# A change to a kernel

A Trainium2 kernel in raw Bass. Each change is traced through the code before it is run; then its result is given, and at the end why.

## The inputs

From the reference program:

~~~python
D_MODEL = 2048
BATCH = 1
SEQ = 512
DEPTH = 1
DEC_BATCH = 1
DEC_SEQ = 64
PAST_LEN = 512
CHUNK = 64
HEAD_DIM = 64
N_HEADS_A = D_MODEL // (2 * HEAD_DIM)
N_KV_A = max(1, N_HEADS_A // 8)
Q_PER_KV = N_HEADS_A // N_KV_A
N_HEADS_B = D_MODEL // (2 * HEAD_DIM)
WINDOW = 128
WIN_CHUNKS = WINDOW // CHUNK
ROPE_THETA = 10000.0
D_FF = 4 * D_MODEL
D_PLE = 256
Q_BLOCK = 128
LN_EPS = 1e-5
ATTN_SCALE = HEAD_DIM ** -0.5
D_A = N_HEADS_A * HEAD_DIM
D_KV_A = N_KV_A * HEAD_DIM
D_B = N_HEADS_B * HEAD_DIM
D_MIX = D_A + D_B
D_IN = D_A + 2 * D_KV_A + 3 * D_B + N_HEADS_B
SPLITS = (D_A, D_A + D_KV_A, D_A + 2 * D_KV_A, D_A + 2 * D_KV_A + D_B,
          D_A + 2 * D_KV_A + 2 * D_B, D_A + 2 * D_KV_A + 3 * D_B)
DEEPNORM_ALPHA = (2.0 * DEPTH) ** 0.25
DEEPNORM_BETA = (8.0 * DEPTH) ** -0.25
kernel_name = "hybrid_swa_sink_fox_stream_step"
_drawn_inputs = setup_inputs
def setup_inputs(seed: int = 0) -> dict:
    key = jax.random.key(seed)
    ks = jax.random.split(key, 24)
    n = jax.random.normal
    f32 = jnp.float32
    swa_len = min(WINDOW, PAST_LEN)
    return {
        "x_prompt": n(ks[0], (BATCH, SEQ, D_MODEL), f32),
        "x_sample": n(ks[1], (DEC_BATCH, DEC_SEQ, D_MODEL), f32),
        "p_prompt": n(ks[2], (DEPTH, BATCH, SEQ, D_PLE), f32),
        "p_sample": n(ks[3], (DEPTH, DEC_BATCH, DEC_SEQ, D_PLE), f32),
        "cache_swa_k": n(ks[4], (DEPTH, DEC_BATCH, swa_len, N_KV_A, HEAD_DIM), f32),
        "cache_swa_v": n(ks[5], (DEPTH, DEC_BATCH, swa_len, N_KV_A, HEAD_DIM), f32),
        "cache_fox_k": n(ks[6], (DEPTH, DEC_BATCH, PAST_LEN, N_HEADS_B, HEAD_DIM), f32),
        "cache_fox_v": n(ks[7], (DEPTH, DEC_BATCH, PAST_LEN, N_HEADS_B, HEAD_DIM), f32),
        "cache_fox_logf": jax.nn.log_sigmoid(3.0 + n(ks[8], (DEPTH, DEC_BATCH, PAST_LEN, N_HEADS_B), f32)),
        "ln0_g": 1.0 + 0.02 * n(ks[9], (D_MODEL,), f32),
        "ln0_b": 0.02 * n(ks[10], (D_MODEL,), f32),
        "w_in": n(ks[11], (DEPTH, D_MODEL, D_IN), f32) * D_MODEL ** -0.5,
        "b_f": 3.0 + 0.5 * n(ks[12], (DEPTH, N_HEADS_B), f32),
        "sinks": n(ks[13], (DEPTH, N_HEADS_A), f32),
        "w_o": n(ks[14], (DEPTH, D_MIX, D_MODEL), f32) * (D_MIX ** -0.5 * DEEPNORM_BETA),
        "ln1_g": 1.0 + 0.02 * n(ks[15], (DEPTH, D_MODEL), f32),
        "ln1_b": 0.02 * n(ks[16], (DEPTH, D_MODEL), f32),
        "w_up": n(ks[17], (DEPTH, D_MODEL, D_FF), f32) * D_MODEL ** -0.5,
        "w_down": n(ks[18], (DEPTH, D_FF, D_MODEL), f32) * (D_FF ** -0.5 * DEEPNORM_BETA),
        "ln2_g": 1.0 + 0.02 * n(ks[19], (DEPTH, D_MODEL), f32),
        "ln2_b": 0.02 * n(ks[20], (DEPTH, D_MODEL), f32),
        "w_pg": n(ks[21], (DEPTH, D_MODEL, D_MODEL), f32) * D_MODEL ** -0.5,
        "b_pg": 0.02 * n(ks[22], (DEPTH, D_MODEL), f32),
        "w_pe": n(ks[23], (DEPTH, D_PLE, D_MODEL), f32) * D_PLE ** -0.5,
    }
def setup_inputs(seed=0):
    import zlib
    import numpy as np
    out = dict(_drawn_inputs(seed))
    spreads = {}
    factors = {'cache_fox_logf': 64.0,
     'ln0_g': 2.766,
     'sinks': 44.536,
     'ln1_g': 2.931,
     'ln1_b': 3.098,
     'ln2_g': 9.548,
     'ln2_b': 9.408,
     'b_pg': 64.0,
     'cache_fox_k': 3.13,
     'cache_fox_v': 4.035,
     'ln0_b': 4.527}
    for name, (base, spread) in spreads.items():
        noise = np.random.default_rng([zlib.crc32(name.encode()), seed]).standard_normal(out[name].shape)
        drawn = base * np.exp(spread * noise) if base else spread * noise
        out[name] = __import__('jax').numpy.asarray(drawn.astype(out[name].dtype))
    for name, factor in factors.items():
        out[name] = (out[name] * factor).astype(out[name].dtype)
    return out
~~~

## The kernel

This version passes the check below. Parts that the changes do not touch are left out, as marked.

~~~python
import concourse.bass as bass
from concourse import mybir
from contextlib import ExitStack
D = 2048
PROMPT, SAMPLE = 512, 64
TOK = PROMPT + SAMPLE
HALF = TOK // 2
KT = D // 128
PAST = 512
WIN = 128
PAD = 16
PAIRS = 8
# ... lines 13 to 15 left out
SCALE = 0.125
# ... lines 17 to 30 left out
T_O = T_FOX + 3 * PAIRS
# ... lines 32 to 63 left out
    return 7 * n + order(n).index(s)
def sums_needed(n, s):
# ... lines 66 to 73 stand in the diff
FIRST_SPLIT_AT = (11, 15)
FOX_SPLIT_AT = (0, 8, 16, 24, 32, 40)
FIRST_FOX_SPLIT_AT = (11, 13, 27, 29, 35, 43)
TURN_AT, ROTATE_AT, QUERY_HI_AT, QUERY_LO_AT = 2, 7, 10, 11
FOX_SLOTS = {5 + 3 * j: [j] for j in range(SLOTS)}
F_X, F_M, F_E, F_W, F_L, F_D, F_R, F_G = (TOK * k for k in range(2, 10))
F_SUM = F_G + TOK
F_ALL = TOK + PAST
F_HI = F_X
# ... lines 83 to 85 left out
F_C = F_NLO + F_ALL
F_ONE = F_C + PAST
# ... lines 88 to 94 stand in the diff
    return const if i is None else i * step + const
class Chain:
    def __init__(self, eng, sem):
        self.eng, self.sem, self.n, self.i, self.step, self.start = eng, sem, 0, None, 0, 0
# ... lines 99 to 102 left out
    def wait(self, back=0):
# ... lines 104 to 122 left out
def halves(ap):
    return ap.rearrange("p (a b) -> p a b", a=2)
# ... lines 125 to 129 left out
LN_PARTS = ((0, ROWS_0, 0, 3), (0, ROWS_0, 3, 5), (1, ROWS_1, 0, 3), (1, ROWS_1, 3, 6), (2, ROWS_0, 0, 5))
def ln_tokens(p):
    L, rows, a, b = LN_PARTS[p]
# ... lines 133 to 139 left out
def tokens_of(h):
    return slice(0, TOK) if h is None else slice(HALF * h, HALF * h + HALF)
def step_of(s):
    return (s % 2, s // 2)
# ... lines 144 to 156 stand in the diff
    AX = mybir.AxisListType.X
    outer = ExitStack()
    with outer:
        def sb(name, shape, dt=f32, scope=outer):
            return scope.enter_context(nc.sbuf_tensor(name, shape, dt))
        def sem(name):
            return outer.enter_context(nc.semaphore(name))
        ident_r = sb("ident_r", [128, 128], f32r)
        ident = ident_r.bitcast(f32)
# ... lines 166 to 174 left out
        w_lo = sb("w_lo", [128, RING, 1024], f32r, ring)
        spare = ExitStack()
# ... lines 177 to 183 stand in the diff
        spare.close()
        stage_r = sb("stage_r", [128, 7, HALF], f32r, spare)
        spare.close()
# ... lines 187 to 202 left out
        early = ExitStack()
        st = sb("st", [128, 2, TOK], f32, early)
# ... lines 205 to 215 stand in the diff
        sk2 = sb("sk2", [128, 2, TOK + WIN], f32r, swa)
        sv = sb("sv", [128, 6, 128], f32, swa)
# ... lines 218 to 224 left out
        rot = sb("rot", [128, TOK], f32, swa)
        rot2 = sb("rot2", [128, TOK], f32, swa)
        k_rot = sb("k_rot", [128, TOK], f32, swa)
        va_t = sb("va_t", [128, TOK], f32, swa)
        ck_t = sb("ck_t", [128, WIN], f32, swa)
# ... lines 230 to 237 stand in the diff
        k_t = sb("k_t", [128, TOK], f32, fox)
        c_t = sb("c_t", [128, PAST], f32, fox)
        fk1 = sb("fk1", [128, 2, TOK], f32r, fox)
        fk2 = sb("fk2", [128, 2, TOK], f32r, fox)
        fc1 = sb("fc1", [128, 2, PAST], f32r, fox)
        fc2 = sb("fc2", [128, 2, PAST], f32r, fox)
        fox.close()
        early.close()
# ... lines 246 to 277 left out
        misc = outer.enter_context(nc.psum_tensor("misc", [128, 2048], f32))
        scores_ps, turn_ps, out_ps = misc[:, 0:1024], misc[:, 1024:1536], misc[:, 1536:2048]
# ... lines 280 to 288 left out
        def ln_bank(p, what):
# ... lines 290 to 292 left out
            first = (1024, 0)[what] + 512 * (p % 2)
# ... lines 294 to 305 left out
        masks = sem("masks")
        zeroed_p, zeroed_v = sem("zeroed_p"), sem("zeroed_v")
# ... lines 308 to 318 left out
        op_act, op_dve, op_pool = sem("op_act"), sem("op_dve"), sem("op_pool")
        va_ready, va_turned, sv_ready = sem("va_ready"), sem("va_turned"), sem("sv_ready")
        kv_out = sem("kv_out")
        f_exp, f_arg, f_log, f_w, f_sum, f_hi, f_rows, f_saved = (sem(n) for n in (
            "f_exp", "f_arg", "f_log", "f_w", "f_sum", "f_hi", "f_rows", "f_saved"))
        clogf_landed = sem("clogf_landed")
        scored = sem("scored")
        negmax = sem("negmax")
        exp_done = sem("exp_done")
        sinks_set = sem("sinks_set")
        normed = sem("normed")
        turned = sem("turned")
        turn_out = sem("turn_out")
        weighed = sem("weighed")
        out_free = sem("out_free")
        v_ready, v_turned, fv_ready = sem("v_ready"), sem("v_turned"), sem("fv_ready")
        k_ready = sem("k_ready")
        v_out, k_out, forget_rows = sem("v_out"), sem("k_out"), sem("forget_rows")
# ... lines 337 to 355 left out
        OP_KV = 4
        OP_FOX_A = OP_KV + 2 * PAIRS
        OP_FOX_P = OP_KV
        def wait_freed(eng, n, i=None, dn=0):
            k, count = freed(n)
            eng.wait_ge(tile_free[k], lin(count, i, dn // 2))
        def token_count(tt):
# ... lines 363 to 373 stand in the diff
            m, ups = n // 2 + 1, (UPS + 1 - n % 2) // 2
            return 16 * m if n < UPS else 16 * ups + 64 * (m - ups)
# ... lines 376 to 393 left out
            return x[:, 0:7, HALF:TOK]
        def late_staging(v, part):
# ... lines 396 to 402 stand in the diff
        @block.sync
        def _(sp):
            sp.dma_start(ident_f[:, :], t["ident"]).then_inc(ident_landed, 16)
# ... lines 406 to 409 left out
            def fetch(u, s):
                sp.wait_ge(w_split, u + 1)
                unit = t["w"][u:u + 1] if isinstance(u, int) else t["w"][bass.ds(u, 1)]
# ... lines 413 to 418 left out
            def quadrant(n, q):
                dst = raw[n % 2][q]
                if n < UPS:
                    v = n + FIRST_PAIR
                    u = U_MLP - 8 + 16 * (v // 2) + 4 * (v % 2) + q
                    sp.dma_start(dst[:, :], t["w"][u:u + 1].rearrange("o p c -> p (o c)")).then_inc(raw_landed[n % 2][q], 16)
# ... lines 425 to 459 left out
        def _(pe):
# ... lines 461 to 583 left out
            def product(g):
                n, s = batch_of(g)
                dst, slot = bank_of(n, s), g % 3
# ... lines 587 to 618 left out
            def ln_turn(start, stop):
                pe.wait_ge(ident_landed, 16)
                for i in range(start, stop):
                    q, tt = stat_group(i)
                    first, n = ROWS_0[tt]
# ... lines 624 to 635 left out
            def ln_sums(p):
                pe.wait_ge(last_s1 if p == 2 else ln_s1, 1 if p == 2 else 1 + KT)
                pe.wait_ge(last_s2 if p == 2 else ln_s2, 1 if p == 2 else 1 + KT)
                L, rows, a, b = LN_PARTS[p]
# ... lines 640 to 644 left out
            def ln_broadcast(p, eye):
                L, rows, a, b = LN_PARTS[p]
                for what in range(2):
                    pe.wait_ge((ln_var, ln_rstd)[what], p + 1)
                    for tt in range(a, b):
                        first, n = rows[tt][0] - rows[a][0], rows[tt][1]
# ... lines 651 to 654 left out
            def attend(kind, j, pair, i=None, dp=0):
                g0, dg = STEPS * pair, STEPS * dp
                q1, k1, k2 = (sq1, sk1, sk2) if kind == "swa" else (fq1, fk1, fk2)
                p, pt = (s_p, s_pt) if kind == "swa" else (f_p, f_pt)
                if j < STEPS:
                    head, qt = step_of(j)
                    if j == 0:
                        pe.wait_ge(out_free, lin(2 * pair + 1, i, 2 * dp))
# ... lines 663 to 670 stand in the diff
                        qb = q1 if kind == "swa" else fq2
                        nc.tensor.matmul(dst, q1[:, head, lhs], ka[:, head, key:key + width], start=True, stop=False)
                        last = nc.tensor.matmul(dst, qb[:, head, lhs], kb[:, head, key:key + width], start=False,
                                                stop=mask is None)
                        if mask is not None:
                            m, mw = mask
# ... lines 677 to 682 stand in the diff
                        if qt == 0:
                            ins = score(at, 128, k1, k2, 0, (win_r[:, 128:256], 128))
# ... lines 685 to 698 stand in the diff
                    head, qt = step_of(s)
                    pe.wait_ge(normed, lin(g0 + s + 1, i, dg))
                    pe.wait_ge(turn_out, lin(g0 + s + 1, i, dg))
# ... lines 702 to 743 stand in the diff
                    nc.tensor.transpose(scores_ps[:, 128 * k:128 * k + 128], src[:, 128 * k:128 * k + 128], ident[:, :])
                return nc.tensor.transpose(scores_ps[0:64, 512:640], src[:, 512:576], ident[:, :])
# ... lines 746 to 753 left out
            def swa_between(c, pair, i=None, dp=0):
                if pair:
                    swa_rest(c, pair - 1, i, dp)
                if c == SWA_FIRST:
                    pe.wait_ge(op_dve, lin(OP_KV + 2 * pair + 2, i, 2 * dp))
                if c >= SWA_FIRST:
                    attend("swa", SWA_SLOTS[c], pair, i, dp)
            def swa_rest(c, pair, i=None, dp=0):
                if SWA_SLOTS.get(KT + c, SLOTS) < SLOTS:
                    attend("swa", SWA_SLOTS[KT + c], pair, i, dp)
            def swa_keys_ready():
                pe.wait_ge(op_dve, OP_KV)
# ... lines 766 to 772 stand in the diff
                    pe.wait_ge(va_out, 1)
                    turn_values(va_t).then_inc(va_turned, 1)
# ... lines 775 to 781 left out
            def fox_between(c, q, i=None, dp=0, slots=FOX_SLOTS):
                pair = PAIRS + q
                if c == 2:
                    wait_freed(pe, T_FOX + 3 * q, i, 3 * dp)
                    pe.wait_ge(exp_done, lin(STEPS * pair + 2, i, STEPS * dp))
                    pe.wait_ge(out_free, lin(2 * pair + 1, i, 2 * dp))
                    turn_values(v_t).then_inc(v_turned, 1)
                if c == min(slots):
                    pe.wait_ge(fv_ready, lin(2 * q + 2, i, 2 * dp))
                    pe.wait_ge(op_dve, lin(OP_FOX_A + 6 * q + 6, i, 6 * dp))
                    pe.wait_ge(op_pool, lin(OP_FOX_P + 6 * q + 6, i, 6 * dp))
                    pe.wait_ge(forget_rows, lin(96 * q + 96, i, 96 * dp))
                    pe.wait_ge(zeroed_p, ZERO_ALL)
# ... lines 795 to 872 left out
        def _(act):
            def copy(out, in_, scale=1.0, func=ACT.Copy):
                return nc.scalar.activation(out, in_, func, scale=scale)
            def split(u, i, du):
# ... lines 877 to 880 left out
                copy(w_hi[:, ring_slot(u), :], w_raw[:, ring_slot(u), :]).then_inc(w_hi_done, 1)
# ... lines 882 to 886 left out
            def ln_root(p):
                L, rows, a, b = LN_PARTS[p]
# ... lines 889 to 892 left out
            def ln_mean(p):
                act.wait_ge(ln_spread, 2 * p + 1)
                a, b = ln_tokens(p)
                copy(MEANS[LN_PARTS[p][0]][:, a:b], ln_bank(p, 0)).then_inc(ln_mu, 1)
            def ln_apply_halves(L, u, between):
                for c, h in half_order():
# ... lines 899 to 907 left out
                    copy(x_hi[:, c, at], acc[:, c, at]).then_inc(half_hi if half else x_hi_done, 1)
                    if L == 0 and half:
                        ahead.upto(u + min(1 + c // 2, 3))
            def ln_apply(L, gen, u, first=0, last=KT):
                for c in range(first, last):
# ... lines 913 to 919 left out
                    copy(x_hi[:, c, :], acc[:, c, :]).then_inc(x_hi_done, 1)
            def attend(kind, j, pair, i=None, dp=0):
                g0, dg = STEPS * pair, STEPS * dp
                p, pt = (s_p, s_pt) if kind == "swa" else (f_p, f_pt)
                if j < STEPS:
                    head, qt = step_of(j)
                    act.wait_ge(negmax, lin(g0 + j + 1, i, dg))
                    act.wait_ge(turned, lin(g0 + 2 + max(0, j - 3), i, dg))
                    at, width = span(kind, j)
                    s = j % 3
                    nc.scalar.activation(p[:, j % 4, 0:width], scores_ps[:, at:at + width], ACT.Exp,
                                         bias=stat[:, s, 0:1], scale=1.0, accum_out=stat[:, s, 1:2]).then_inc(exp_done, 1)
                if 3 <= j <= STEPS + 2:
                    s = j - 3
                    head, qt = step_of(s)
# ... lines 935 to 954 stand in the diff
            act.dma_start(cols[:, :], t["cols"]).then_inc(cols_landed, 16)
            FURTHER = ((cos_t[:, :], "cos"), (sin_t[:, :], "sin"), (win_f[:, :], "win"), (tri_f[:, :], "tri"), (sinks[:, :], "sinks"),
                       (bf[:, :], "bf"), (ck_t[:, :], "swa_ck"), (cv_t[:, :], "swa_cv_t"), (sv[:, 5, :], "swa_cv"))
# ... lines 958 to 962 left out
            def second_first(c, h):
# ... lines 964 to 967 left out
                if h is None:
                    for dst, name in FURTHER[c - LEAD::KT - LEAD]:
                        act.dma_start(dst, t[name]).then_inc(consts, 16)
            act.wait_ge(cols_landed, 16)
            ln_apply_halves(0, U_KV, second_first)
# ... lines 973 to 978 stand in the diff
                copy(dst[64:128, 1, n[0]:n[1]], src[64:128, :], SCALE if dst is sq1 else 1.0).then_inc(op_act, 1)
            window(sk1, ck_t, (CACHE_COL, CACHE_COL + WIN))
            act.wait_ge(tile_done, 1)
            copy(halves(z_t[:, :]), tile_ps(T_KV)).then_inc(z_ready, 1)
            act.wait_ge(tile_done, 2)
            copy(halves(va_t[:, :]), tile_ps(T_KV + 1)).then_inc(va_out, 1)
            ahead.upto(U_KV + 9)
            def query_tile(att, i=None, dp=0):
                act.wait_ge(tile_done, lin(T_QA + att + 1, i, dp))
                act.wait_ge(turned_z, lin(5 * att + 5, i, 5 * dp))
                copy(halves(z_t[:, :]), tile_ps(T_QA + att)).then_inc(z_ready, 1)
# ... lines 990 to 995 left out
            copy(sv[:, 0:4, :], scores_ps[:, 0:512].rearrange("p (a b) -> p a b", a=4)).then_inc(sv_ready, 1)
            copy(sv[0:64, 4, :], scores_ps[0:64, 512:640]).then_inc(sv_ready, 1)
# ... lines 998 to 1004 left out
            def gates(k):
                if k == 39:
                    act.wait_ge(f_sum, 1)
                    copy(f_tmp.bitcast(f32r)[:, F_HI:F_HI + TOK + PAST], f_tmp[:, F_SUM:F_SUM + TOK + PAST]).then_inc(f_hi, 1)
            def swa_part(c, att, i=None, dp=0):
# ... lines 1010 to 1013 left out
                if c == QUERY_HI_AT and att:
                    act.wait_ge(rot_ready, lin(att + 2, i, dp))
                    act.wait_ge(scored, lin(STEPS * att, i, STEPS * dp))
                    window(sq1, rot, (0, TOK))
                if c in SWA_SLOTS:
                    attend("swa", SWA_SLOTS[c], att, i, dp)
            def swa_pair(q, att, i=None, dp=0):
                for c in range(KT):
# ... lines 1022 to 1034 left out
            def own(dst, src, n, scale=1.0):
                copy(dst[0:64, 0, 0:n], src[0], scale).then_inc(op_act, 1)
                copy(dst[64:128, 1, 0:n], src[1], scale).then_inc(op_act, 1)
# ... lines 1038 to 1045 stand in the diff
                copy(fv[0:64, 4, :], scores_ps[0:64, 512:640]).then_inc(fv_ready, 1)
            def operand_high(c):
                if c < 8:
                    act.wait_ge(units_begun, 3 + U_O)
                else:
                    act.wait_ge(tile_done, T_O)
                act.wait_ge(out_free, 1 + 2 * (c + 1))
                copy(x_hi[:, c, :], acc[:, c, :]).then_inc(x_hi_done, 1)
            def fox_pair(q, att, i=None, dp=0):
                for c in range(3 * KT):
# ... lines 1056 to 1062 left out
                    if att is not None:
                        if c == 0:
                            fox_queries(att, i, dp)
                        if c == 2:
                            fox_values(att, i, dp)
                        for j in FOX_SLOTS.get(c, ()) if c != 46 else (SLOTS,):
                            attend("fox", j, PAIRS + att, i, dp)
                    if q is not None:
                        if c == 17:
                            act.wait_ge(tile_done, lin(T_FOX + 3 * q + 1, i, 3 * dp))
                            if q:
                                act.wait_ge(v_out, lin(16 * q, i, 16 * dp))
                            copy(halves(v_t[:, :]), tile_ps(T_FOX + 3 * q)).then_inc(tile_free[(T_FOX + 3 * q) % 2], 1)
                        if c == 33:
# ... lines 1077 to 1079 left out
                            copy(halves(k_t[:, :]), tile_ps(T_FOX + 3 * q + 1))\
# ... lines 1081 to 1097 left out
            for k in range(KT):
                if k % 4 == 0:
                    ahead.upto(U_O + k // 4 + 2)
                if k == 2:
                    fox_values(7)
                if LAST_READY + k < KT - 1:
                    operand_high(LAST_READY + k)
                for j in LAST_SLOTS.get(k, ()):
                    attend("fox", j, 2 * PAIRS - 1)
            attend("fox", SLOTS, 2 * PAIRS - 1)
# ... lines 1108 to 1125 left out
            def temps_hi(k):
                act.wait_ge(temp_made, 4 * k + 4)
                copy(t_r[:, k, :, 0, :], t_f[:, k, :, 1, :]).then_inc(temp_hi, 1)
# ... lines 1129 to 1132 left out
            def operand_hi(g):
# ... lines 1134 to 1138 left out
                copy(o_hi[g % 3][:, :], raw[n % 2][SOURCE[s]][:, :]).then_inc(op_hi_done, 1)
            def take(n, s):
# ... lines 1141 to 1146 left out
                copy(hidden_blk(n)[:, k, :], bank_of(n, s)).then_inc(evac[s], 1)
# ... lines 1148 to 1296 left out
        def _(dve):
# ... lines 1298 to 1331 left out
            def ln_spreads(p, bst, count):
                L, rows, a, b = LN_PARTS[p]
# ... lines 1334 to 1339 left out
            def ln_moments(p):
                L, rows, a, b = LN_PARTS[p]
# ... lines 1342 to 1349 left out
            def ln_root(p):
                L, rows, a, b = LN_PARTS[p]
# ... lines 1352 to 1399 left out
            def attend(kind, j, pair, i=None, dp=0):
                g0, dg = STEPS * pair, STEPS * dp
                p = s_p if kind == "swa" else f_p
                if j < STEPS:
                    dve.wait_ge(scored, lin(g0 + j + 1, i, dg))
                    at, width = span(kind, j)
                    V.reduce_max(stat[:, j % 3, 0:1], scores_ps[:, at:at + width], AX, negate=True).then_inc(negmax, 1)
                if 1 <= j <= STEPS:
                    s = (j - 1) % 3
                    dve.wait_ge(exp_done, lin(g0 + j + 2, i, dg))
                    at, width = span(kind, j - 1)
# ... lines 1411 to 1432 left out
            def second_first(c, h):
                if h == 0 and c in (1, 2, 3, 4):
                    first = {1: 15, 2: 16, 3: 17, 4: 18}[c]
# ... lines 1436 to 1443 left out
            def lows(pairs, count, i=None, dc=0):
                for (dst, src, hi, scale), k in zip(pairs, range(len(pairs))):
                    dve.wait_ge(op_act, lin(count + k + 1, i, dc))
                    ins = V.scalar_tensor_tensor(dst, src, scale, hi, ALU.mult, ALU.subtract).then_inc(op_dve, 1)
                return ins
# ... lines 1449 to 1451 left out
            def turn(r, part, i=None, dr=0):
                out = rot if r else k_rot
                if part == 0:
# ... lines 1455 to 1457 left out
                    if r > 1:
                        dve.wait_ge(op_dve, lin(OP_KV + 2 * r - 2, i, 2 * dr))
# ... lines 1460 to 1463 left out
            def rotate(r, i=None, dr=0):
                out = rot if r else k_rot
# ... lines 1466 to 1468 left out
            def row(col, n=TOK):
                return f_tmp[:, col:col + n]
# ... lines 1471 to 1478 stand in the diff
            dve.wait_ge(h0_saved, 64)
            V.tensor_scalar(halves(row(F_D)), tile_ps(2)[0:16], bf[:, :], None, ALU.add).then_inc(tile_free[0], 1)
# ... lines 1481 to 1494 left out
            def gates(k):
# ... lines 1496 to 1530 left out
                if k == 36:
                    chain.add(V.tensor_tensor_scan(row(F_SUM + TOK, PAST), row(F_X, PAST), row(F_C, PAST), 0.0, ALU.add, ALU.add))
                    chain.wait()
                    last = F_SUM + TOK + PAST - 1
                    V.tensor_tensor_scan(row(F_SUM + PROMPT, SAMPLE), row(F_X, SAMPLE), row(F_G + PROMPT, SAMPLE),
                                         row(last, 1), ALU.add, ALU.add).then_inc(f_sum, 1)
# ... lines 1537 to 1566 left out
            with dve.Fori(0, 2) as i:
                chain.enter(i, 2 * STEPS)
                for j in range(2):
                    swa_pair(4 + j, 3 + j, i, 2)
                chain.leave(2)
            ahead.leave(2, 4)
# ... lines 1573 to 1580 stand in the diff
            def fox_pair(q, att, i=None, dp=0):
                n0, dn, df = T_FOX + 3 * (q or 0), 3 * dp, 6 * dp
# ... lines 1583 to 1627 left out
            def residual(dst, n, i=None, dn=0):
                dve.wait_ge(tile_done, lin(n + 1, i, dn))
                d = feature_tile(acc, lin(n - T_O, i, dn)) if dst is None else dst
                if dst is None:
                    V.scalar_tensor_tensor(halves(d), halves(d), ALPHA, tile_ps(n), ALU.mult, ALU.add).then_inc(tile_free[n % 2], 1)
# ... lines 1633 to 1664 left out
            def last_half(h):
                tile, ps = acc[:, 15, tokens_of(h)], tile_ps(T_O + 15)[:, h, :]
# ... lines 1667 to 1748 left out
            def take_down(n, s):
# ... lines 1750 to 1762 left out
                for b, h in parts:
                    dst = tiles[:, b, h]
# ... lines 1765 to 1908 left out
        def _(pool):
# ... lines 1910 to 1914 left out
            def duplicate(dst, n, parts, count, i=None, dc=0):
                for k, (d, s) in enumerate(parts):
                    pool.wait_ge(op_act, lin(count + k + 1, i, dc))
                    if k or count:
                        pool.wait_ge(op_pool, lin(pool_count(count) + k, i, dc))
                    if i is not None:
                        settle(pool)
                    P.tensor_copy(d, s).then_inc(op_pool, 1)
# ... lines 1923 to 1929 stand in the diff
                pool.wait_ge(ln_h, 4 * q + 4)
                pool.dma_start(h_at[:, 4 * q:4 * q + 4, :], acc[:, 4 * q:4 * q + 4, :]).then_inc(h0_saved, 16)
            cc = slice(CACHE_COL, CACHE_COL + WIN)
            duplicate(sk1, WIN, [(sk1[64:128, 0, cc], sk1[0:64, 0, cc]), (sk1[0:64, 1, cc], sk1[64:128, 1, cc])], 0)
            lanes_free(op_pool, 2)
            pool.wait_ge(x_ready, 2 + KT)
            pool.wait_ge(h0_saved, 64)
            pool.dma_start(f_row(F_C, PAST), t["clogf"]).then_inc(clogf_landed, 16)
            kk = slice(0, TOK)
# ... lines 1939 to 1942 left out
            for new, cached, name in ((k_rot, ck_t, "swa_k"), (va_t, cv_t, "swa_v")):
                pool.dma_start(t[name + "_p"], new[:, PROMPT - WIN:PROMPT]).then_inc(kv_out, 16)
                pool.dma_start(t[name + "_s"][:, 0:WIN - SAMPLE], cached[:, SAMPLE:WIN]).then_inc(kv_out, 16)
                pool.dma_start(t[name + "_s"][:, WIN - SAMPLE:WIN], new[:, PROMPT:TOK]).then_inc(kv_out, 16)
            pool.wait_ge(f_rows, 4)
            pool.dma_start(t["logf"], f_row(F_G, TOK)).then_inc(f_saved, 16)
            for k, (q, kk_, cc_) in enumerate(((F_HI, F_ONE, F_ONE), (F_LO, F_ONE, F_ONE), (F_ONE, F_NHI, F_NHI), (F_ONE, F_NLO, F_NLO))):
                pool.dma_start(t["rows_q"][:, k, :], f_row(q, TOK)).then_inc(f_saved, 16)
                pool.dma_start(t["rows_k"][:, k, :], f_row(kk_, TOK)).then_inc(f_saved, 16)
                pool.dma_start(t["rows_c"][:, k, :], f_row(cc_ if cc_ == F_ONE else cc_ + TOK, PAST)).then_inc(f_saved, 16)
            pool.wait_ge(kv_out, 96)
            pool.wait_ge(f_saved, 16 * 13)
            def zeros(first, parts):
                for k, z in enumerate(parts):
                    P.memset(z, 0.0).then_inc(zeroed_p, 1)
                    lanes_free(zeroed_p, first + k + 1)
            def other_halves(m):
                return m[64:128, 0, :].bitcast(f32), m[0:64, 1, :].bitcast(f32)
            pool.wait_ge(op_dve, OP_KV + 2 * PAIRS)
            zeros(ZERO_SWA, (*other_halves(fk2), *other_halves(fc2)))
            def fox_pair(q, att, i=None, dp=0):
                dn, df = 3 * dp, 6 * dp
# ... lines 1965 to 1971 stand in the diff
                        settle(pool)
                    pool.dma_start(c_v[:, :, :], dram(t["cv"], att, 1, dp).rearrange("o p k c -> p (o k) c")).then_inc(cv_landed, 16)
                if q is None:
                    return
                if q or i is not None:
                    pool.wait_ge(op_dve, lin(OP_FOX_A + 6 * q - 2, i, df))
# ... lines 1978 to 1984 left out
                pool.wait_ge(scored, lin(STEPS * (PAIRS + q), i, STEPS * dp))
                if i is not None:
                    settle(pool)
# ... lines 1988 to 1997 stand in the diff
                if i is not None:
                    settle(pool)
                pool.dma_start(dram(t["fox_k"], q, 1, dp).rearrange("o p c -> p (o c)"), k_t[:, :]).then_inc(k_out, 16)
                duplicate(fk1, TOK, [(fk1[64:128, 0, :], fk1[0:64, 0, :]), (fk1[0:64, 1, :], fk1[64:128, 1, :])],
                          OP_FOX_A + 6 * q, i, df)
                duplicate(fc1, PAST, [(fc1[64:128, 0, :], fc1[0:64, 0, :]), (fc1[0:64, 1, :], fc1[64:128, 1, :])],
                          OP_FOX_A + 6 * q + 2, i, df)
# ... lines 2005 to 2041 left out
            def acc_in(k, first, last):
                pool.dma_start(acc[:, first:last, :], h_at[:, first:last, :]).then_inc(acc_landed[k], 16)
# ... lines 2044 to 2097 left out
def kernel(x_prompt, x_sample, p_prompt, p_sample, cache_swa_k, cache_swa_v, cache_fox_k, cache_fox_v, cache_fox_logf,
# ... lines 2099 to 2112 left out
    qa, ka, va, qb, kb, vb = (wi[:, a:b] for a, b in ((0, 1024), (1024, 1152), (1152, 1280), (1280, 2304), (2304, 3328), (3328, 4352)))
    qa = qa.reshape(D, 2, 8, 64).transpose(0, 2, 1, 3).reshape(D, 1024)
    fox = np.stack([units(vb).reshape(8, 2, 128, 1024), units(kb).reshape(8, 2, 128, 1024), units(qb).reshape(8, 2, 128, 1024)], 1)
# ... lines 2116 to 2120 left out
    first = np.concatenate([ka, va, wi[:, 4352:4368], np.zeros((D, 112), np.float32), qa[:, 0:128]], 1)
# ... lines 2122 to 2159 left out
    def rows(a, lo, hi):
# ... lines 2161 to 2170 left out
~~~

## The check

Each version is built for the chip and then run in the instruction-level simulator with its race detector on. The run must end, and the outputs must be finite and agree with the reference within bounds. A version can fail by a data race, a semaphore race, a deadlock, NaN or inf, wrong values, a read of memory that it has not written, or a refusal by the build. The simulator fills memory that was never written with NaN and refuses most reads of bytes that still belong to an earlier tile.

## Change 1, to the kernel above

~~~diff
--- before.py
+++ after.py
@@ -66,8 +66,8 @@
     if edge(n) or n == UPS:
         return {P5: 1, P6: 2, P3: 3, P7: 4}.get(s, 0)
     return {P5: 1, P6: 2, P7: 3, P3: 4}.get(s, 0)
-STEPS = 10
-SLOTS = STEPS + 4
+STEPS = 9
+SLOTS = STEPS + 5
 SWA_FIRST = 15
 SWA_SLOTS = {c: c - SWA_FIRST for c in range(SWA_FIRST, SWA_FIRST + SLOTS + 1)}
 SPLIT_AT = (11, 13)
@@ -88,7 +88,9 @@
 N_CONSTS = 9
 CACHE_COL = TOK
 P_COLS = PAST + SAMPLE
-SINK_A, SINK_B = 1, 258
+SINK_A, SINK_B, SINK_S = 1, 258, 261
+OUT_S = 1024 - SAMPLE
+Q_COLS = TOK + SAMPLE
 LAST_SLOTS = {4: [0], 5: [1, 2], **{c: [c - 3] for c in range(6, 13)}, 13: [10, 11], 14: [12, 13]}
 LAST_READY = 10
 def lin(const, i, step):
@@ -144,13 +146,15 @@
 def span(kind, j):
     head, qt = step_of(j)
     if kind == "swa":
-        keys = 128 if qt == 0 else 256 if qt < 4 else WIN + SAMPLE
+        if qt == 4:
+            return SINK_S, 1 + SAMPLE + WIN
+        keys = 128 if qt == 0 else 256
         return 512 * (j % 2) + (SINK_A if head == 0 else SINK_B - keys), 1 + keys
     return (512 * (j % 2), 128 * (qt + 1)) if qt < 4 else (0, PAST + SAMPLE)
 def turn_width(kind, qt):
     if kind == "swa":
-        return 128 if qt == 0 else 256 if qt < 4 else 128
-    return 128 * (qt + 1) if qt < 4 else 5 * SAMPLE
+        return 128 if qt == 0 else 256
+    return 128 * (qt + 1) if qt < 4 else 512
 def build(nc, t):
     f32, f32r = mybir.dt.float32, mybir.dt.float32r
     ACT, ALU = mybir.ActivationFunctionType, mybir.AluOpType
@@ -177,7 +181,7 @@
         s_p = sb("s_p", [128, 4, 2 * 128 + 1], f32, spare)
         s_pt = sb("s_pt", [128, 2, 256], f32, spare)
         spare.close()
-        f_pt = sb("f_pt", [128, 2, 512], f32, spare)
+        f_pt = sb("f_pt", [128, 2, 512 + 2 * SAMPLE], f32, spare)
         c_v = sb("c_v", [128, 4, 128], f32, spare)
         spare.close()
         ln1_rows = sb("ln1_rows", [128, 2, TOK], f32, spare)
@@ -205,11 +209,12 @@
         SH, WK = st[:, 0, :], st[:, 1, :]
         tri_r = sb("tri_r", [128, 128], f32r, early)
         tri_f = sb("tri_f", [128, 128], f32, early)
+        tri_s = sb("tri_s", [128, SAMPLE], f32r, early)
         swa = ExitStack()
         sums = sb("sums", [128, 2, TOK], f32, swa)
         S1, S2 = sums[:, 0, :], sums[:, 1, :]
         swa.close()
-        sq1 = sb("sq1", [128, 2, TOK], f32r, swa)
+        sq1 = sb("sq1", [128, 2, Q_COLS], f32r, swa)
         win_r = sb("win_r", [128, 256], f32r, swa)
         sinks = sb("sinks", [128, 2 * PAIRS], f32, swa)
         sk1 = sb("sk1", [128, 2, TOK + WIN], f32r, swa)
@@ -230,8 +235,8 @@
         cv_t = sb("cv_t", [128, WIN], f32, swa)
         swa.close()
         fox = ExitStack()
-        fq1 = sb("fq1", [128, 2, TOK], f32r, fox)
-        fq2 = sb("fq2", [128, 2, TOK], f32r, fox)
+        fq1 = sb("fq1", [128, 2, Q_COLS], f32r, fox)
+        fq2 = sb("fq2", [128, 2, Q_COLS], f32r, fox)
         fv = sb("fv", [128, 5, 128], f32, fox)
         f_p = sb("f_p", [128, 4, P_COLS], f32, fox)
         v_t = sb("v_t", [128, TOK], f32, fox)
@@ -363,11 +368,8 @@
             return 128 if tt < 4 else TOK - 512
         def sink_col(pair, head, i, dp):
             if i is None:
-                return sinks[:, 2 * pair + head:2 * pair + head + 1].to_broadcast([128, 2])
-            return sinks[:, bass.ds(i * (2 * dp) + (2 * pair + head), 1)].to_broadcast([128, 2])
-        def sink_places(head):
-            at = (SINK_A, SINK_B)[head]
-            return scores_ps.rearrange("p (b c) -> p b c", b=2)[:, :, at]
+                return sinks[:, 2 * pair + head:2 * pair + head + 1]
+            return sinks[:, bass.ds(i * (2 * dp) + (2 * pair + head), 1)]
         def settle(eng):
             eng.sem_inc(settled, 1)
         def raw_count(n):
@@ -396,7 +398,7 @@
             region = dop[:, REGION[{(LATE, 0): P1, (LATE, 1): P2, (LATE + 1, 0): P3, (LATE + 1, 1): P4}[v, part]], :, 4:8, :]
             return (0, 4, region[:, 0, 0:4, :]), (4, 3, region[:, 1, 0:3, :])
         block = outer.enter_context(nc.Block())
-        ZERO_SWA, ZERO_ALL = 2, 2 + 6
+        ZERO_SWA, ZERO_ALL = 3, 3 + 8
         f_tmp = acc[0:16, :, :].rearrange("p k t -> p (k t)")
         def f_row(col, n):
             return f_tmp[:, col:col + n]
@@ -663,8 +665,8 @@
                         if kind == "swa":
                             pe.wait_ge(sinks_set, lin(pair + 1, i, dp))
                     both = kind == "fox" and qt == 4
-                    pe.wait_ge(exp_done, lin(g0 + j + (2 if both else 1), i, dg))
-                    lhs = slice(128 * qt, 128 * qt + 128) if qt < 4 else slice(TOK - 128, TOK)
+                    pe.wait_ge(exp_done, lin(g0 + j + (2 if both or j == 0 else 1), i, dg))
+                    lhs = slice(128 * qt, 128 * qt + 128)
                     ins = None
                     def score(at, width, ka, kb, key, mask=None):
                         dst = scores_ps[:, at:at + width]
@@ -677,6 +679,22 @@
                             last = nc.tensor.matmul(scores_ps[:, at + width - mw:at + width], ident_r[:, :], m,
                                                     start=False, stop=True)
                         return last
+                    def sample_queries(q, head):
+                        if head == 0:
+                            return q[:, 0, PROMPT:PROMPT + 128]
+                        blocks = q.rearrange("p h (a c) -> p (h a) c", c=SAMPLE)
+                        zeros_at, sample_at = TOK // SAMPLE, (Q_COLS + PROMPT) // SAMPLE
+                        return blocks[:, zeros_at:sample_at + 1:sample_at - zeros_at, :]
+                    def sample_scores(at, width, ka, kb, key, mask=None):
+                        dst = scores_ps[:, at:at + width]
+                        qb = q1 if kind == "swa" else fq2
+                        for head in range(2):
+                            nc.tensor.matmul(dst, sample_queries(q1, head), ka[:, head, key:key + width], start=head == 0, stop=False)
+                            last = nc.tensor.matmul(dst, sample_queries(qb, head), kb[:, head, key:key + width], start=False,
+                                                    stop=head == 1 and mask is None)
+                        if mask is not None:
+                            last = nc.tensor.matmul(dst, ident_r[:, :], mask, start=False, stop=True)
+                        return last
                     at = 512 * (j % 2)
                     if kind == "swa":
                         at = span(kind, j)[0] + (1 if head == 0 else 0)
@@ -685,14 +703,13 @@
                         elif qt < 4:
                             ins = score(at, 256, k1, k2, 128 * (qt - 1), (win_r[:, :], 256))
                         else:
-                            score(at, 128, k1, k2, CACHE_COL)
-                            ins = score(at + WIN, SAMPLE, k1, k2, PROMPT)
+                            ins = sample_scores(SINK_S + 1, SAMPLE + WIN, k1, k2, PROMPT)
                     else:
                         if qt < 4:
                             ins = score(at, 128 * (qt + 1), k1, k2, 0, (tri_r[:, :], 128))
                         else:
-                            score(0, PAST, fc1, fc2, 0)
-                            ins = score(512, SAMPLE, k1, k2, PROMPT, (tri_r[:, 64:128], SAMPLE))
+                            sample_scores(0, PAST, fc1, fc2, 0)
+                            ins = sample_scores(512, SAMPLE, k1, k2, PROMPT, tri_s[:, :])
                     ins.then_inc(scored, 1)
                 if 3 <= j <= STEPS + 2:
                     s = j - 3
@@ -702,42 +719,46 @@
                     if qt == 4 and i is not None:
                         settle(pe)
                     cols_ = key_cols(kind, qt, head)
+                    if qt == 4 and kind == "fox":
+                        pe.wait_ge(exp_done, lin(g0 + STEPS + 2, i, dg))
                     for k, col in enumerate(cols_):
                         if qt < 4:
                             ins = nc.tensor.transpose(turn_ps[:, 128 * k:128 * k + 128], p[:, s % 4, col:col + 128], ident[:, :])
                         else:
-                            keys = SAMPLE if k == len(cols_) - 1 else 128
-                            ins = nc.tensor.transpose(turn_ps[0:keys, 64 * k:64 * k + 64], p[64:128, s % 4, col:col + keys],
-                                                      ident[64:128, 64:128])
+                            keys = sample_keys(kind, k)
+                            dst = scores_ps[0:keys, 512:640] if k == 4 else turn_ps[0:keys, 128 * k:128 * k + 128]
+                            ins = nc.tensor.transpose(dst, p[:, s % 4, col:col + keys], ident[:, :])
                     ins.then_inc(turned, 1)
                 if j >= 5 and j % 2 == 1:
-                    s = j - 4
+                    s = min(j - 4, STEPS - 1)
                     qt = step_of(s)[1]
                     pe.wait_ge(turn_out, lin(g0 + s + 2, i, dg))
                     if qt == 4:
                         pe.wait_ge(exp_done, lin(g0 + STEPS + 2, i, dg))
                     if qt == 4 and kind == "fox":
                         pe.wait_ge(cv_landed, lin(16 * (pair - PAIRS) + 16, i, 16 * dp))
-                    width = 128 if qt < 4 else SAMPLE
-                    dst = out_ps[:, 128 * qt:128 * qt + 128] if qt < 4 else scores_ps[:, 512 - SAMPLE:512]
+                    dst = out_ps[:, 128 * qt:128 * qt + 128] if qt < 4 else scores_ps[:, OUT_S:1024]
                     vals = value_tiles(kind, qt)
                     for k, (vt, at) in enumerate(vals):
-                        keys = SAMPLE if qt == 4 and k == len(vals) - 1 else 128
+                        keys = sample_keys(kind, k) if qt == 4 else 128
                         for head in range(2):
                             rows = slice(64 * head, 64 * head + 64)
-                            ins = nc.tensor.matmul(dst[rows], vt[0:keys, at, rows],
-                                                   pt[0:keys, head, width * k:width * k + width],
+                            probs = pt[0:keys, head, 128 * k:128 * k + 128] if qt < 4 else \
+                                pt[0:keys, 0, 128 * k + SAMPLE * head:128 * k + SAMPLE * head + SAMPLE]
+                            ins = nc.tensor.matmul(dst[rows], vt[0:keys, at, rows], probs,
                                                    start=k == 0, stop=k == len(vals) - 1)
-                            if k == len(vals) - 1:
+                            if k == len(vals) - 1 and (qt < 4 or head == 1):
                                 ins.then_inc(weighed, 1)
             def key_cols(kind, qt, head):
                 if kind == "swa":
                     first = 1 - head
-                    return [first] if qt == 0 else [first, first + 128]
+                    return [first] if qt == 0 else [first, first + 128] if qt < 4 else [1, 1 + SAMPLE]
                 return [128 * k for k in range(qt + 1)]
+            def sample_keys(kind, k):
+                return SAMPLE if k == (0 if kind == "swa" else 4) else 128
             def value_tiles(kind, qt):
                 if kind == "swa":
-                    return [(sv, 0)] if qt == 0 else [(sv, qt - 1), (sv, qt)] if qt < 4 else [(sv, 5), (sv, 4)]
+                    return [(sv, 0)] if qt == 0 else [(sv, qt - 1), (sv, qt)] if qt < 4 else [(sv, 4), (sv, 5)]
                 return [(fv, k) for k in range(qt + 1)] if qt < 4 else [(c_v, k) for k in range(4)] + [(fv, 4)]
             def turn_values(src):
                 for k in range(4):
@@ -766,7 +787,7 @@
                 pe.wait_ge(op_pool, OP_KV)
                 pe.wait_ge(zeroed_p, ZERO_SWA)
                 pe.wait_ge(sv_ready, 2)
-                pe.wait_ge(masks, 3)
+                pe.wait_ge(masks, 5)
                 pe.wait_ge(consts, 16 * N_CONSTS)
             def first_between(c):
                 if c == 2:
@@ -935,20 +956,25 @@
                     act.wait_ge(turned, lin(g0 + s + 3, i, dg))
                     act.wait_ge(weighed, lin(g0 + s + 1, i, dg))
                     width = turn_width(kind, qt)
-                    copy(pt[:, s % 2, 0:width], turn_ps[:, 0:width]).then_inc(turn_out, 1)
+                    ins = copy(pt[:, s % 2, 0:width], turn_ps[:, 0:width])
+                    if kind == "fox" and qt == 4:
+                        ins = copy(pt[0:SAMPLE, s % 2, 512:512 + 2 * SAMPLE], scores_ps[0:SAMPLE, 512:512 + 2 * SAMPLE])
+                    ins.then_inc(turn_out, 1)
                 if j in (12, 14):
-                    act.wait_ge(weighed, lin(g0 + 2 + (8 if j == 12 else 10), i, dg))
+                    act.wait_ge(weighed, lin(g0 + 2 + (8 if j == 12 else STEPS), i, dg))
                     kt = lin(pair, i, dp)
                     dst = feature_tile(acc, kt)
                     if j == 12:
                         copy(dst[:, 0:PROMPT], out_ps[:, :]).then_inc(out_free, 1)
                     else:
-                        copy(dst[:, PROMPT:TOK], scores_ps[:, 512 - SAMPLE:512]).then_inc(out_free, 1)
+                        copy(dst[:, PROMPT:TOK], scores_ps[:, OUT_S:1024]).then_inc(out_free, 1)
                         if kind == "swa" and (i is not None or pair < PAIRS - 1):
                             sinks_in(pair + 1, i, dp)
             def sinks_in(pair, i=None, dp=0):
-                copy(sink_places(0), sink_col(pair, 0, i, dp))
-                copy(sink_places(1), sink_col(pair, 1, i, dp)).then_inc(sinks_set, 1)
+                copy(scores_ps[:, SINK_A:SINK_A + 1], sink_col(pair, 0, i, dp))
+                copy(scores_ps[:, 512 + SINK_B:512 + SINK_B + 1], sink_col(pair, 1, i, dp))
+                copy(scores_ps[0:64, SINK_S:SINK_S + 1], sink_col(pair, 0, i, dp)[0:64])
+                copy(scores_ps[64:128, SINK_S:SINK_S + 1], sink_col(pair, 1, i, dp)[64:128]).then_inc(sinks_set, 1)
             act.sem_inc(exp_done, 2)
             act.sem_inc(turn_out, 1)
             act.sem_inc(out_free, 1)
@@ -973,6 +999,8 @@
             act.wait_ge(consts, 16 * N_CONSTS)
             copy(ident_r[:, :], ident_f[:, :]).then_inc(masks, 1)
             copy(tri_r[:, :], tri_f[:, :]).then_inc(masks, 1)
+            copy(tri_s[0:64, :], tri_f[0:64, 0:64]).then_inc(masks, 1)
+            copy(tri_s[64:128, :], tri_f[64:128, 64:128]).then_inc(masks, 1)
             copy(win_r[:, :], win_f[:, :]).then_inc(masks, 1)
             def window(dst, src, n):
                 copy(dst[0:64, 0, n[0]:n[1]], src[0:64, :], SCALE if dst is sq1 else 1.0).then_inc(op_act, 1)
@@ -1038,8 +1066,8 @@
             def fox_queries(att, i=None, dp=0):
                 act.wait_ge(tile_done, lin(T_FOX + 3 * att + 3, i, 3 * dp))
                 ps = tile_ps(T_FOX + 3 * att + 2)
-                copy(halves(fq1[0:64, 0, :]), ps[0:64], SCALE).then_inc(op_act, 1)
-                copy(halves(fq1[64:128, 1, :]), ps[64:128], SCALE).then_inc(op_act, 1)
+                copy(halves(fq1[0:64, 0, 0:TOK]), ps[0:64], SCALE).then_inc(op_act, 1)
+                copy(halves(fq1[64:128, 1, 0:TOK]), ps[64:128], SCALE).then_inc(op_act, 1)
             def fox_values(att, i=None, dp=0):
                 act.wait_ge(v_turned, lin(att + 1, i, dp))
                 copy(fv[:, 0:4, :], scores_ps[:, 0:512].rearrange("p (a b) -> p a b", a=4)).then_inc(fv_ready, 1)
@@ -1471,8 +1499,8 @@
             def rounded(col):
                 return f_tmp.bitcast(f32r)[:, col:col + F_ALL]
             def query_lows(att, i=None, dp=0):
-                lows([(sq1[64:128, 0, :], rot[0:64, :], sq1[0:64, 0, :], SCALE),
-                      (sq1[0:64, 1, :], rot[64:128, :], sq1[64:128, 1, :], SCALE)], OP_KV + 2 * att, i, 2 * dp)
+                lows([(sq1[64:128, 0, 0:TOK], rot[0:64, :], sq1[0:64, 0, 0:TOK], SCALE),
+                      (sq1[0:64, 1, 0:TOK], rot[64:128, :], sq1[64:128, 1, 0:TOK], SCALE)], OP_KV + 2 * att, i, 2 * dp)
             dve.wait_ge(x_ready, 2 + KT)
             turn(0, 0)
             dve.wait_ge(tile_done, 3)
@@ -1573,8 +1601,8 @@
             def fox_queries(att, i=None, dp=0):
                 n = T_FOX + 3 * att + 2
                 ps = tile_ps(n)
-                lows([(halves(fq1[64:128, 0, :]), ps[0:64], halves(fq1[0:64, 0, :]), SCALE),
-                      (halves(fq1[0:64, 1, :]), ps[64:128], halves(fq1[64:128, 1, :]), SCALE)],
+                lows([(halves(fq1[64:128, 0, 0:TOK]), ps[0:64], halves(fq1[0:64, 0, 0:TOK]), SCALE),
+                      (halves(fq1[0:64, 1, 0:TOK]), ps[64:128], halves(fq1[64:128, 1, 0:TOK]), SCALE)],
                      OP_FOX_A + 6 * att + 4, i, 6 * dp)
                 dve.wait_ge(op_dve, lin(OP_FOX_A + 6 * att + 6, i, 6 * dp))
                 dve.sem_inc(tile_free[n % 2], 1)
@@ -1923,7 +1951,7 @@
             pool.sem_inc(turned, 2)
             pool.sem_inc(weighed, 2)
             pool.sem_inc(units_begun, 3)
-            for k, z in enumerate((sk2[64:128, 0, :].bitcast(f32), sk2[0:64, 1, :].bitcast(f32))):
+            for k, z in enumerate((sk2[64:128, 0, :].bitcast(f32), sk2[0:64, 1, :].bitcast(f32), sq1[:, 0, TOK:Q_COLS].bitcast(f32))):
                 P.memset(z, 0.0).then_inc(zeroed_p, 1)
                 lanes_free(zeroed_p, k + 1)
             for q in range(4):
@@ -1965,7 +1993,7 @@
                 def dram(tensor, index, n, step):
                     return tensor[index:index + n] if i is None else tensor[bass.ds(i * step + index, n)]
                 if att is not None:
-                    duplicate(fq2, TOK, [(fq2[0:64, 0, :], fq1[0:64, 0, :]), (fq2[64:128, 1, :], fq1[64:128, 1, :])],
+                    duplicate(fq2, TOK, [(fq2[0:64, 0, 0:TOK], fq1[0:64, 0, 0:TOK]), (fq2[64:128, 1, 0:TOK], fq1[64:128, 1, 0:TOK])],
                               OP_FOX_A + 6 * att + 4, i, df)
                     pool.wait_ge(weighed, lin(2 + STEPS * (PAIRS + att), i, STEPS * dp))
                     if i is not None:
@@ -1988,10 +2016,10 @@
                 if q == 0:
                     pool.wait_ge(out_free, 1 + 2 * PAIRS)
                     pool.wait_ge(weighed, 2 + STEPS * PAIRS)
-                    zeros(ZERO_SWA + 4, other_halves(fq2))
+                    zeros(ZERO_SWA + 4, (*other_halves(fq2), fq1[:, 0, TOK:Q_COLS].bitcast(f32), fq2[:, 0, TOK:Q_COLS].bitcast(f32)))
                 for dst, name in ((fq2, "rows_q"), (fk2, "rows_k"), (fc2, "rows_c")):
                     for head, at in ((0, 64), (1, 0)):
-                        pool.dma_start(dst[at:at + 4, head, :].bitcast(f32),
+                        pool.dma_start(dst[at:at + 4, head, 0:PAST if dst is fc2 else TOK].bitcast(f32),
                                        dram(t[name], 2 * q + head, 1, 2 * dp).rearrange("o r c -> (o r) c"))\
                             .then_inc(forget_rows, 16)
                 wait_freed(pool, T_FOX + 3 * q + 1, i, dn)
~~~

### Trace

1. Hunks in order.
- `STEPS` 10→9, `SLOTS` stays 14.
- New `SINK_S`=261, `OUT_S`=960, `Q_COLS`=640.
- `span` and `turn_width` change for qt 4.
- `f_pt` grows to 640 columns; `tri_s` is new; `sq1`, `fq1`, `fq2` grow to 640 columns.
- `sink_col` loses its broadcast; `sink_places` goes.
- `ZERO_SWA`, `ZERO_ALL` become 3, 11.
- PE: wait for j==0, `sample_scores`, full-width sample transposes, one sample weighing, key and value order, `masks` 5.
- ACT: second copy for fox qt 4, `OUT_S` reads, four sink copies, two `tri_s` copies.
- ACT and DVE query writes are cut to `0:TOK`.

2. Step map. `step_of(8)` is (0, 4), so one sample step serves both heads. For `sample_queries(q, 0)` the columns are 512:640 of head 0: 64 sample queries, then the zero block 576:640. For head 1, 640/64 gives 10 blocks per head; `zeros_at`=9 and `sample_at`=1152/64=18. The slice `9:19:9` takes block 9 (head 0's zeros) and block 18 (head 1's 512:576). Rows 0:64 therefore get head 0 and rows 64:128 get head 1. Block 19 is never read, so its missing write is harmless.

3. Accumulation. `start=head == 0` stands only on the first of four matmuls; the others add. The first one covers all 128 output rows, so its clear covers the whole group, as the Trainium skill's PSUM page requires of the first matmul. SWA writes 262:454, inside bank 0. Fox writes 0:512 in bank 0 and 512:576 in bank 1 as two groups. Every group fits in one bank.

4. Zero blocks. Early Pool memsets make `zeroed_p` 1, 2, 3, the third being `sq1[:, 0, 576:640]`; `swa_keys_ready` waits 3. Then `zeros(3, 4 parts)` gives 7 and `zeros(7, 4 parts)` gives 11; PE waits `ZERO_ALL`=11. The fq2 zero block overlaps `other_halves(fq2)` in rows 64:128, but both write zero on Pool with `lanes_free` between them. The row DMAs follow and stop at `TOK`, so they leave the block alone.

5. Does the early `sq1` memset hit `sums`, which has the same base? Bytes 2304:2560 of the region are S2's first 64 columns. `ln_sums` waits `last_s1` for p==2 and `ln_s1` for 1+KT otherwise, a count that fits only one layer norm; `LN_PARTS[2]` is L=1, after attention. The first norm has `ln_turn` with `stat_group` instead. The lines that write S2 are left out, so this rests on those waits. On them, the sums come long after the zeros have served.

6. Overlay of fox on swa. swa: sq1 5120, win_r 1024, sinks 64, sk1 5632, sk2 5632, sv 3072, ending at 20544 apart from padding. fox: fq1 5120, fq2 10240, fv 12800, f_p 22016, then v_t, k_t, c_t, fk1; fk2 begins at 33280. `v_t` and the early fk2/fc2 zeros stay above sv. The fq1 and fq2 zeros overlie sq1, win_r, sinks and sk1, but follow `out_free` 17 and `weighed` 2+72: swa has then finished.

7. Space. f_pt with c_v is 5120+2048=7168 bytes; stage_r in the same scope is 7·288·4=8064, so the scope's peak does not rise. What is placed over that scope in lines 187 to 202 is left out. The fox set grows by 1024 and `tri_s` by 256; the total cannot be formed.

8. Score waits. `exp_done` begins at 2. For j=0, g0+2 means the previous pair's step 8 is read; that step was in bank 0, the bank of j=0, which explains the new term. j=1 waits g0+2; j=4 waits g0+5, exp 2 done. Fox j=8 waits g0+10, exp 7 done, as bank 1 is also written. SWA j=8 waits g0+9, exp 6 done, and uses bank 0 only.

9. Turning step 8, at PE j=11. `normed` g0+9 comes from DVE j=9; `turn_out` g0+9 from ACT j=10. SWA columns 1 and 65 with 64 and 128 keys match keys 512:576 then 576:704 and values (sv,4),(sv,5). ACT copies 256 columns; rows 64:128 of the first block are old but were written by earlier steps, and `pt[0:keys]` excludes them. Fox sends k=4 to `scores_ps[0:64, 512:640]` after `exp_done` g0+11, when all exponentials have read bank 1.

10. Weighing. j=5, 7, 9, 11 give s=1, 3, 5, 7 and two increments each; j=13 gives s=min(9,8)=8 and one, on head 1. From 2, the pair ends at g0+11 = 2+STEPS. PE at j=13 waits `turn_out` g0+10, initial 1 plus nine. It reads slot 0, which ACT filled with `s % 2`=0; for k=4 the range 512+64·head is exactly the second copy. Head 0's matmuls precede head 1's last one, and matmuls complete in program order by the Trainium skill's TensorE page, so one increment suffices.

11. Can ACT overwrite pt slot 0 too early? At s=8 it waits `weighed` g0+9, which is head 0 of qt 3, the reader of s=6. In the next pair s=0 waits only for the new g0+1, one short of the previous step 8. However, ACT's own j=14 waited g0_old+2+STEPS before that, in its program order. That wait closes the gap.

12. p slots: next j=0 uses slot 0, last used by step 8. ACT waits `turned` g0+2, all nine old transposes included.

13. Output and sinks. The sample output is 960:1024 in bank 1, written after `exp_done` g0+11, and in fox after the second turn copy (`turn_out`). ACT reads it at j=14. Sinks land at 1, 770 and 261; head 0 steps use 1:258, head 1 steps 514:771, step 8 261:454. None erases another's sink. The two half copies give each head its own sink rows. PE j=0 waits both `out_free` and `sinks_set`.

14. Masks. Increments: ident, tri, tri_s twice, win = 5. Both halves of `tri_s` hold a diagonal 64×64 block of tri, the same causal pattern. It is added once with `stop=True`.

15. Cycles. PE j=11 needs ACT j=10 and exp 8; ACT j=11 needs PE j=11's transposes and the first weighed increment of the same slot; ACT j=12 needs g0+10, from PE j=11. PE j=13 needs ACT j=11. No loop arises. No printed line waits on `settled`. The DVE chain uses `2 * STEPS`; its body in the normalising lines is left out.

16. Operands. The stationary pattern has 128 columns in two runs with partitions in dim 0. Sink writes are fp32 into PSUM from ACT. The row DMAs keep matching shapes: 576 for fq2 and fk2, 512 for fc2.

17. Weighing. No printed line yields a fault. The riskiest new access is the fox transpose into bank 1 beside the scores, closed by `pe.wait_ge(exp_done, lin(g0 + STEPS + 2, i, dg))` and the later `turn_out` wait. What remains is the unseen use of `sums`, the scope above f_pt and the space total. The forecast is a pass.

Verdict before the run: it passes the check (chance of passing: 80 in 100).

### Result

The version was refused by the build.

~~~text
AssertionError: matmul: the stationary operand (lhsT) lowers to [[1280, 128], [576, 2], [1, 64]], which must be a [K, M] pattern with exactly one free dimension (got 3 dims including the partition dim); slice or rearrange lhsT so its free dims merge (the compiler back end: "RHS AP can only have one free dimension")
  line 777, in swa_between: swa_rest(c, pair - 1, i, dp)
  line 784, in swa_rest: attend("swa", SWA_SLOTS[KT + c], pair, i, dp)
  line 706, in attend: ins = sample_scores(SINK_S + 1, SAMPLE + WIN, k1, k2, PROMPT)
  line 692, in sample_scores: nc.tensor.matmul(dst, sample_queries(q1, head), ka[:, head, key:key + width], start=head == 0, stop=False)
~~~

## Trying a fix

The build refuses a stationary operand `[[1280, 128], [576, 2], [1, 64]]`: 128 partitions, then two runs of 64 columns, 576 apart. Only one free dimension is legal. The traceback reaches it from the SWA step through `sample_scores`. In `sample_queries`, the change's slice of `blocks` for head 1 takes blocks 9 and 18; (18 - 9) * 64 = 576, so the runs cannot merge. Head 0's 512:640 is one run. Step 16 of the trace accepted the two runs. The fox `q1` and `qb` calls share the slip. A repair needs one run per head. Head 1 can use columns 448:576 over 128 output rows as a finished group; head 0's 512:576 then starts its own group on rows 0:64 and overwrites the unwanted prompt scores. This needs no new query layout or count, unlike moving the zeros.

~~~diff
--- before.py
+++ after.py
@@ -680,19 +680,13 @@
                                                     start=False, stop=True)
                         return last
-                    def sample_queries(q, head):
-                        if head == 0:
-                            return q[:, 0, PROMPT:PROMPT + 128]
-                        blocks = q.rearrange("p h (a c) -> p (h a) c", c=SAMPLE)
-                        zeros_at, sample_at = TOK // SAMPLE, (Q_COLS + PROMPT) // SAMPLE
-                        return blocks[:, zeros_at:sample_at + 1:sample_at - zeros_at, :]
                     def sample_scores(at, width, ka, kb, key, mask=None):
-                        dst = scores_ps[:, at:at + width]
                         qb = q1 if kind == "swa" else fq2
-                        for head in range(2):
-                            nc.tensor.matmul(dst, sample_queries(q1, head), ka[:, head, key:key + width], start=head == 0, stop=False)
-                            last = nc.tensor.matmul(dst, sample_queries(qb, head), kb[:, head, key:key + width], start=False,
-                                                    stop=head == 1 and mask is None)
-                        if mask is not None:
-                            last = nc.tensor.matmul(dst, ident_r[:, :], mask, start=False, stop=True)
+                        for head, rows in ((1, 128), (0, SAMPLE)):
+                            dst = scores_ps[0:rows, at:at + width]
+                            nc.tensor.matmul(dst, q1[:, head, TOK - rows:TOK], ka[:, head, key:key + width], start=True, stop=False)
+                            last = nc.tensor.matmul(dst, qb[:, head, TOK - rows:TOK], kb[:, head, key:key + width], start=False,
+                                                    stop=mask is None)
+                            if mask is not None:
+                                last = nc.tensor.matmul(dst, ident_r[:, 0:rows], mask, start=False, stop=True)
                         return last
                     at = 512 * (j % 2)
~~~

Every stationary slice is now one run. Head 0's matmuls write only rows 0:64 and head 1's group is finished, so head 1's rows 64:128 stand, and the mask is added once to each kept row. `scored` still follows the last matmul. The zero blocks remain written but idle. The new risk is the overlapping start; beyond it the refusal may have hidden a fault in the `sums` overlay, the space total or a left-out consumer of `STEPS`. A pass remains likely. Chance of passing: 72 in 100.

The patched version passed the check.

The run confirms that one run per head satisfies the build and that the two overlapping groups give right values in the simulator; the patched version was not run on a chip. The patch cures the fault for the check and keeps the single sample step for both heads. It gives up the zero blocks: the `Q_COLS` widening and the three memsets of `TOK:Q_COLS` now serve nothing and could go. Fox step 8 issues one more mask matmul per key range that has a mask.

## Why change 1 failed

The rule that decides is in the build's message: the free dims of a matmul's stationary operand must merge into one. Before the change each printed matmul of queries and keys took a slice of one head, as in `q1[:, head, lhs]`, which is one run of 128 columns. The overwrite in the patch rests on the Trainium skill's PSUM page: a first matmul clears the bits, not the data, and head 0's matmuls write only rows 0:64, so head 1's rows 64:128 stay.

On a chip. The build refuses this version, so no program exists and nothing reaches a chip.

The trace in hindsight. Step 16 is where it went wrong. It wrote "The stationary pattern has 128 columns in two runs with partitions in dim 0" and took that as legal. Only the partition rule and the column total were tested; whether a stationary operand may have two free dimensions was assumed. Step 2 had already worked out blocks 9 and 18 but stopped at which values they hold and never wrote the step and count pairs. The operand form was new to the printed kernel and in need of a rule of its own. The steps on semaphores, banks and overlays could not bear on this refusal. Step 17 then wrote "No printed line yields a fault", which is false, and its list of what remained left the operand form out. The patched version passed with the semaphore counts, the tile sizes and the zeroing of the change untouched, so the doubts that step 17 did list came to nothing in the check.

To carry over. When a change gives a matmul a new form of stationary operand, write out its step and count pairs: by the build's message, the free dims must merge into one.
